# A change to a kernel

A Trainium2 kernel in raw Bass. Each change is traced through the code before it is run; then its result is given, and at the end why.

## The inputs

From the reference program:

~~~python
D_MODEL = 2048
BATCH = 1
SEQ = 256
DEPTH = 1
D_CONV = D_MODEL // 2
CONV_GROUPS = 16
CONV_WIDTH = 3
D_ATTN = D_MODEL - D_CONV
N_HEADS = 8
HEAD_DIM = D_ATTN // N_HEADS
D_MIX = D_CONV + D_ATTN
D_IN = 4 * D_CONV + 4 * D_ATTN
MOBA_BLOCK = 256
MOBA_TOPK = 3
Q_CHUNK = 64
EPS = 1e-6
CTX_LEN = 256
GRID_W = 64
HEAD_DIM_2 = 64
N_Q_HEADS = D_MODEL // (2 * HEAD_DIM_2)
N_KV_HEADS = N_Q_HEADS // 4
ATTN_WIDTH = N_Q_HEADS * HEAD_DIM_2
KV_WIDTH = N_KV_HEADS * HEAD_DIM_2
POOL_WINDOWS = (2, 4, 8, 16)
POOL_GROUPS = len(POOL_WINDOWS)
POOL_WIDTH = D_MODEL - ATTN_WIDTH
POOL_GROUP_DIM = POOL_WIDTH // POOL_GROUPS
MIX_WIDTH = ATTN_WIDTH + POOL_WIDTH
IN_WIDTH = ATTN_WIDTH + 2 * KV_WIDTH + POOL_WIDTH
D_FF = 4 * D_MODEL
WINDOW = 128
BLOCK = 128
ROPE_BASE = 10000.0
N_MOD = 6
NEG_INF = -1e30
_drawn_inputs = setup_inputs
def setup_inputs(seed=0):
    out = dict(first_inputs(seed))
    for name, value in second_inputs(seed + 1).items():
        if name != "x":
            out[name + "_2"] = value
    return out
def setup_inputs(seed=0):
    import zlib
    import numpy as np
    out = dict(_drawn_inputs(seed))
    spreads = {}
    factors = {'ctx_2': 4.045,
     'norm_attn_w_2': 8.0,
     'norm_mlp_w_2': 7.36,
     'attn_sink_2': 8.0,
     'pool_scale_2': 3.065,
     'final_norm_w_2': 2.915}
    for name, (base, spread) in spreads.items():
        noise = np.random.default_rng([zlib.crc32(name.encode()), seed]).standard_normal(out[name].shape)
        drawn = base * np.exp(spread * noise) if base else spread * noise
        out[name] = __import__('jax').numpy.asarray(drawn.astype(out[name].dtype))
    for name, factor in factors.items():
        out[name] = (out[name] * factor).astype(out[name].dtype)
    return out
~~~

## The kernel

This version passes the check below. Parts that the changes do not touch are left out, as marked.

~~~python
from contextlib import ExitStack, contextmanager
import numpy as np
import concourse.bass as bass
from concourse import mybir
ALU = mybir.AluOpType
ACT = mybir.ActivationFunctionType
AX = mybir.AxisListType
F32 = mybir.dt.float32
F32R = mybir.dt.float32r
BF16 = mybir.dt.bfloat16
P = 128
T = 256
D = 2048
KT = D // P
HALF = KT // 2 * P
# ... lines 16 to 19 left out
CONV_TILES = 8
UNITS_IN, UNITS_OUT = 64, 16
UNITS_KV, UNITS_Q, UNITS_U = 8, 8, 8
MLP_GROUPS = 4
U_OUT1 = UNITS_IN
U_KV = U_OUT1 + UNITS_OUT
U_Q = U_KV + UNITS_KV
U_POOL = U_Q + UNITS_Q
U_OUT2 = U_POOL + UNITS_U
# ... lines 29 to 34 stand in the diff
VEC = {}
_at = 0
for _name, _n in (("gain1", 16), ("conv_w", 24), ("conv_gain", 8), ("attn_gain", 8), ("q_gain", 1), ("k_gain", 1),
                  ("norm_attn", 16), ("norm_mlp", 16), ("b_ada", 96), ("pool_scale", 8), ("final", 16),
                  ("c", 16), ("c_ctx", 16)):
    VEC[_name] = _at
    _at += _n
NVEC = _at
ADA_TILES = 96
# ... lines 44 to 46 left out
LAPS = {
    "act q": {"p_turned": 4, "p_copied": 4, "hi_done": 4, "values": 2, "nt_hi": 2, "tile": 2, "es_ready": 2, "probs_ready": 8},
    "act up": {"relu_done": 2, "nt_hi": 2, "hi_done": 4},
    "act down": {"hi_done": 4},
    "act last down": {"hi_done": 4, "sqs": 2, "sq_ready": 2},
    "dve w_out": {"nt_ready": 4, "lo_done": 8, "nt": 4, "inC": 4, "sqs": 4, "sq_added": 4},
    "dve q": {"p_turned": 4, "p_copied2": 4, "rot": 2, "seq": 14, "rope_done": 2, "qr_ready": 2, "nt": 2, "inB": 2, "scores": 8, "negmax_ready": 2, "lo_done": 4, "tile": 2, "probs_scaled": 8},
    "dve w_out_2": {"lo_done": 8, "sqs": 4, "sq_added": 4, "x_hi": 4, "inA": 4},
    "dve up": {"relu_done": 2, "seq": 2, "lo_done": 4, "nt": 2, "inB": 2},
    "dve down": {"seq": 2, "lo_done": 4},
    "dve gate down": {"seq": 4, "lo_done": 8, "gate_taken": 2},
    "dve last down": {"seq": 6, "lo_done": 4, "sqs": 2, "sq_added": 2},
}
class Turns:
    def __init__(self):
        self.base, self.i, self.per, self.local = {}, None, {}, {}
    def value(self, name, back=0):
        v = self.base.get(name, 0) + self.local.get(name, 0) - back
        if self.i is None or not self.per.get(name, 0):
# ... lines 66 to 85 left out
def program(nc, t_in, out):
    with ExitStack() as ctx:
        def sb(name, shape, dt=F32):
            return ctx.enter_context(nc.sbuf_tensor(name, shape, dt))
        def sem(name):
            return ctx.enter_context(nc.semaphore(name))
        resid = sb("resid", [P, KT, T])
        actA_all = sb("actA", [P, KT * WIDE], F32R)
        actA = actA_all[:, 0:KT * 2 * T].rearrange("p (k n) -> p k n", k=KT)
# ... lines 95 to 97 left out
        hi = sb("hi", [P, RING, HALF], F32R)
        lo = sb("lo", [P, RING, HALF], F32R)
        ada_raw = sb("ada_raw", [P, 2, 4, 512])
        vec = sb("vec", [P, NVEC])
# ... lines 102 to 105 left out
        ones = sb("ones", [P, P])
# ... lines 107 to 110 left out
        ss = sb("ss", [P, 12])
# ... lines 112 to 115 left out
        t4 = sb("t4", [P, 4, T])
        sq = sb("sq", [P, 2, T])
        sm = sb("sm", [P, 48])
        W = sb("W", [P, 4096])
# ... lines 120 to 135 left out
        y2 = W[:, 2048:2560].rearrange("p (s t) -> p s t", s=2)
        qr = W[:, 2560:2816]
        t2a, t2b = W[:, 2816:3072], W[:, 3072:3328]
        with nc.sbuf_tensor("x_tok", [P, 2, D], F32) as x_tok, nc.sbuf_tensor("ctx_tok", [P, 2, D], F32) as ctx_tok:
            xg = x_tok[:].rearrange("p a (k t) -> p (a k) t", t=T)
        xsq = W[:].rearrange("p (k t) -> p k t", t=T)
        with nc.sbuf_tensor("mix1", [P, 4, 8, T], F32) as mix1:
            pass
        y_attn, z_attn, y_conv, z_conv = (mix1[:, i] for i in range(4))
        with nc.sbuf_tensor("actC", [P, KT, 2 * T], F32R) as actC:
            pass
        with nc.sbuf_tensor("blk2", [P, 8192], F32) as blk2:
# ... lines 148 to 159 left out
        pool_w = ada_raw[:, 0].rearrange("p k n -> p (k n)").rearrange("p (g k n) -> p g k n", g=4, k=2)
        G = [ctx.enter_context(nc.psum_tensor(f"G{i}", [P, 512], F32)) for i in range(2)]
        ADA = ctx.enter_context(nc.psum_tensor("ADA", [P, 512], F32))
        M = ctx.enter_context(nc.psum_tensor("M", [P, 512], F32))
        S = [ctx.enter_context(nc.psum_tensor(f"S{i}", [P, 512], F32)) for i in range(4)]
        BC = M[:, 0:T]
        SUMS = S[1][:, 3 * P:3 * P + 4]
        ROT = M[:, T:2 * T]
        PART = S[0][:, 3 * P:3 * P + 4]
        CTX_BC = S[3][:, T:2 * T]
        ORDER = (0, 2, 1, 3)
        small_in = sem("small_in")
# ... lines 172 to 178 stand in the diff
        hi_done = sem("hi_done")
        lo_done = sem("lo_done")
        w_used = sem("w_used")
        evac_done = sem("evac_done")
        ada_used = sem("ada_used")
        ada_copied = sem("ada_copied")
        ada_taken, part_summed, part_added = sem("ada_taken"), sem("part_summed"), sem("part_added")
        ada_summed = sem("ada_summed")
        ada_added = sem("ada_added")
# ... lines 188 to 197 left out
        nt_ready = sem("nt_ready")
        nt_hi = sem("nt_hi")
        inA, inB, inC = sem("inA"), sem("inB"), sem("inC")
# ... lines 201 to 216 left out
        out_ready, out_sent = sem("out_ready"), sem("out_sent")
        dve_seq, act_seq = sem("dve_seq"), sem("act_seq")
        block = ctx.enter_context(nc.Block())
        @block.sync
        def _(sp):
            stream, ada_w = t_in["stream"], t_in["w_ada"]
            def place(n):
                unit, half = n // 2, n % 2
                if U_Q <= unit < U_OUT2:
# ... lines 226 to 235 stand in the diff
            sp.dma_start(vec[:], t_in["vec"]).then_inc(vec_in, 16)
            for b in range(4):
                sp.dma_start(resid[:, 4 * b:4 * b + 4, :], t_in["xT"][:, 4 * b:4 * b + 4, :]).then_inc(x_in[b], 16)
                if b == 0:
# ... lines 240 to 255 stand in the diff
                    ada_load(n, 0, ada_used, n)
                elif u == U_OUT1 - 2:
                    ada_load(4 * KT, 0, ada_used, 2 * KT)
                elif u == U_KV - 4:
                    ada_load(4 * KT + 1, 1, ada_taken, 2 * KT)
                weight(2 * u % RING, 2 * u + 8)
                weight((2 * u + 1) % RING, 2 * u + 9)
            e = 2
            for u in range(U_KV, U_OUT2):
# ... lines 265 to 267 left out
                weight(2 * u % RING, 2 * u + 8)
                weight((2 * u + 1) % RING, 2 * u + 9)
            def weights(first, last):
                with sp.Fori(0, 2 * (last - first) // RING) as i:
                    for j in range(RING):
                        weight(j, i * RING + 2 * first + 8 + j)
            def gate_load(k):
                m, g = divmod(k, 4)
                src = ada_w[5 * KT:6 * KT].rearrange("(n m) p (g c) -> m g p n c", m=4, g=4)[m, g]
                if k > 1:
                    sp.wait_ge(gate_taken, 1 * (k - 1))
                sp.dma_start(ada_raw[:, k % 2], src).then_inc(gate_full[k % 2], 16)
            weights(U_OUT2, U_MLP)
            sp.wait_ge(pool_ready, 4)
# ... lines 282 to 295 left out
            for i in range(4):
                sp.wait_ge(out_ready, i + 1)
                sp.dma_start(out[:, 4 * i:4 * i + 4, :], resid[:, 4 * i:4 * i + 4, :]).then_inc(out_sent, 16)
            sp.wait_ge(out_sent, 64)
        def one(i, add=0):
            return slice(i + add, i + add + 1) if isinstance(i, int) else bass.ds(i + add if add else i, 1)
        class At:
            def __init__(self, base, per=0, i=0):
                self.base, self.per, self.i = base, per, i
            def unit(self, j, add=0, times=1):
                v = (self.base + j) * times + add
                return v if isinstance(self.i, int) and not self.i else self.i * (self.per * times) + v
# ... lines 308 to 311 left out
        def _(pool):
            pool.memset(neg_half[:], -0.5).then_inc(const_ready, 1)
            pool.memset(ms[:], 1.0).then_inc(const_ready, 1)
            pool.memset(ss[:], 0.0).then_inc(const_ready, 1)
# ... lines 316 to 324 left out
            pool.memset(W[:, 2816:2818], 0.0).then_inc(pad_ready, 1)
# ... lines 326 to 328 left out
            for s in range(4):
                pool.dma_start(ctx_raw[:, s], t_in["ctxT"][:, s]).then_inc(ctx_full[s], 16)
            with pool.Fori(0, 3) as i:
                for s in range(4):
                    pool.wait_ge(inC, i * 4 + s + 1)
                    pool.dma_start(ctx_raw[:, s:s + 1], t_in["ctxT"][:, bass.ds(i * 4 + 4 + s, 1)]).then_inc(ctx_full[s], 16)
            power(13)
            pool.wait_ge(w_used, 2 * U_KV + 8)
            pool.dma_start(inv_count, t_in["inv_count"]).then_inc(blk2_in, 16)
            pool.dma_start(rope, t_in["rope"]).then_inc(blk2_in, 16)
            pool.dma_start(rot, t_in["rot"]).then_inc(blk2_in, 16)
            pool.dma_start(sinks, t_in["sinks"]).then_inc(blk2_in, 16)
            pool.memset(upad2, 0.0).then_inc(sink_ready, 1)
            pool.wait_ge(ada_used, 2 * KT + KT)
            pool.dma_start(pool_w, t_in["pool_w"]).then_inc(pool_in, 16)
            pool.wait_ge(w_used, 2 * U_OUT2 + 2)
# ... lines 345 to 349 left out
        def _(pe):
            turn = Turns()
            def half_unit(at, j, half, x, ready=None, ready_base=0, extra=0):
                slot = (2 * j + half) % RING
                pe.wait_ge(lo_done, at.unit(j, 1 + half, 2))
                if half == 0 and not (isinstance(at.i, int) and at.base + j < 2):
                    pe.wait_ge(evac_done, at.unit(j, -1))
                bank, wide = G[j % 2][:, 0:T], G[j % 2][:, 0:T + extra]
                for n in range(KT // 2):
                    k = half * KT // 2 + n
                    if ready is not None:
                        pe.wait_ge(ready, ready_base + k + 1)
                    cols = slice(n * P, (n + 1) * P)
                    pe.matmul(wide, hi[:, slot, cols], x[:, k, 0:T + extra], start=(k == 0), stop=False, skip_group_check=True)
                    pe.matmul(wide, lo[:, slot, cols], x[:, k, 0:T + extra], start=False, stop=False, skip_group_check=True)
                    m = pe.matmul(bank, hi[:, slot, cols], x[:, k, T + extra:2 * T + extra], start=False, stop=(k == KT - 1),
                                  skip_group_check=True)
                m.then_inc(w_used, 1)
            def unit(at, j, x, ready=None, ready_base=0, ada=None):
                half_unit(at, j, 0, x, ready, ready_base)
                if ada is not None:
                    if ada % KT == 0 and ada > 0:
                        ada_turn()
                    else:
                        ada_rows(ada)
                half_unit(at, j, 1, x, ready, ready_base)
                if ada is not None and ada % KT == 0 and ada > 0:
                    ada_rows(ada)
            def pair_unit(at, j, x, ready=None, ready_base=0):
                pe.wait_ge(lo_done, at.unit(j, 2, 2))
                pe.wait_ge(evac_done, at.unit(j, -1))
                bank = G[j % 2]
                for k in range(KT):
                    slot, n = (2 * j + k // 8) % RING, k % 8
                    if ready is not None:
                        pe.wait_ge(ready, ready_base + k + 1)
                    cols = slice(n * P, (n + 1) * P)
                    pe.matmul(bank[:], hi[:, slot, cols], x[:, k, :], start=(k == 0), stop=False, skip_group_check=True)
                    m = pe.matmul(bank[:, 0:T], lo[:, slot, cols], x[:, k, 0:T], start=False, stop=(k == KT - 1),
                                  skip_group_check=True)
                    if n == 7:
                        m.then_inc(w_used, 1)
            def ada_rows(n):
                block, k = divmod(n, KT)
                if n == 0:
                    pe.wait_ge(c_ready, 2)
                elif k == 0:
                    pe.wait_ge(ada_added, block)
                slot, load = (0, n + 1) if n < 2 * KT else (n % 2, 2 * KT + (n - 2 * KT) // 2 + 1)
                pe.wait_ge(ada_full[slot], 16 * load)
                for g in range(4):
                    m = pe.matmul(ADA[32 * g:32 * g + 32, :], cpad[:, 4 * (k % 4) + g, 6 - 2 * (k // 4):38 - 2 * (k // 4)], ada_raw[:, slot, g, :],
                                  start=(k == 0), stop=(k == KT - 1), tile_position=(0, 32 * g), skip_group_check=True)
                m.then_inc(ada_used, 1)
            def ada_turn():
                pe.wait_ge(ada_copied, turn.next("block"))
                for m in range(4):
                    x = pe.matmul(ADA[:, 8 * m:8 * m + 8], adas[:, m * P:(m + 1) * P], sel8[:], start=(m == 0), stop=(m == 3),
                                  skip_group_check=True)
                x.then_inc(ada_summed, 1)
            def part_sums(n):
# ... lines 411 to 413 left out
                for m in range(4):
                    x = pe.matmul(PART[:, m:m + 1], part[:, m * P:(m + 1) * P], ones[:, 0:1], start=(m == 0), stop=(m == 3),
                                  skip_group_check=True)
                x.then_inc(part_summed, 1)
            def token_sums(tiles, wait_sq=True):
# ... lines 419 to 421 left out
                if not (isinstance(n, int) and n == 0):
                    pe.wait_ge(sum_taken, n)
                for c, x in enumerate(tiles):
                    m = pe.matmul(SUMS[:, c:c + 1], x, ones[:, 0:1], start=(c == 0), stop=(c == len(tiles) - 1),
                                  skip_group_check=True)
                m.then_inc(sum_ready, 1)
            def broadcast(dst=BC):
                pe.wait_ge(diag_ready, turn.next("norm"))
                pe.matmul(dst, ones[:], diag, start=True, stop=True, skip_group_check=True).then_inc(bc_ready, 1)
            def head_scores():
                pe.wait_ge(qk_ready, turn.next("head"))
                pe.matmul(S[0][:, 0:P], qg[:, 0:P], kn[:, 0:P], start=True, stop=False, skip_group_check=True)
                pe.matmul(S[0][:, 0:P], maskb[:, 0], maskb[:, 1], start=False, stop=False, skip_group_check=True)
                pe.matmul(S[0][:, P:3 * P], qg[:, P:T], kn[:], start=False, stop=False, skip_group_check=True)
                pe.matmul(S[0][:, T:3 * P], maskb[:, 0], maskb[:, 1], start=False, stop=True,
                          skip_group_check=True).then_inc(scores_ready, 1)
# ... lines 438 to 442 left out
                    m = pe.transpose(S[1][:, n * P:(n + 1) * P], P1[:, n * P:(n + 1) * P], ident[:])
                m.then_inc(p_turned, 1)
            def head_values():
                pe.wait_ge(p_copied, turn.value("head"))
                pe.wait_ge(v_copied, turn.value("head"))
                pe.matmul(S[3][:, 0:T], Vt1[:, 0:P], PT1[:, 0:T], start=True, stop=False, skip_group_check=True)
                pe.matmul(S[3][:, P:T], Vt1[:, P:T], PT1[:, T:3 * P], start=False, stop=True,
                          skip_group_check=True).then_inc(head_ready, 1)
# ... lines 451 to 462 stand in the diff
                    broadcast(CTX_BC)
                if prev and h % 2 == 0:
                    part_sums(h // 2 - 1)
                unit(at, 2, actA, ada=2 * h + 1)
                if prev:
                    head_values()
                token_sums(ss0 + ss1)
                unit(at, 3, actA)
                broadcast()
                if prev:
                    token_sums(ss0)
            def conv_body(h):
                at, tail, last = At(4 * h), h == HEADS, h == HEADS + CONV_TILES - 1
                if tail:
                    half_unit(at, 0, 0, actA)
                    ada_turn()
                    half_unit(at, 0, 1, actA)
                    head_scores()
                else:
                    unit(at, 0, actA, ada=2 * h)
                if h == HEADS + 1:
                    token_sums(ss1)
                unit(at, 1, actA)
                if tail:
                    head_turn()
                    ada_rows(2 * h)
                if h == HEADS + 1:
                    broadcast()
                if h % 2 == 0:
                    part_sums(h // 2 - 1)
                unit(at, 2, actA, ada=2 * h + 1)
                if tail:
                    head_values()
                half_unit(at, 3, 0, actA)
                if last:
                    token_sums(ss1)
                half_unit(at, 3, 1, actA)
                if tail:
                    token_sums(ss0)
# ... lines 502 to 518 stand in the diff
            broadcast()
            def out_tiles(n, ks, ready=False):
                at, bank = At(U_OUT1), G[n % 2][:, 0:T]
                for k in ks:
                    if ready:
                        pe.wait_ge(inB, k + 1)
                    slot, cols = (2 * n + k // 8) % RING, slice(k % 8 * P, (k % 8 + 1) * P)
                    pe.matmul(bank, hi[:, slot, cols], actB[:, k, 0:T], start=(k == 0), stop=False, skip_group_check=True)
                    pe.matmul(bank, lo[:, slot, cols], actB[:, k, 0:T], start=False, stop=False, skip_group_check=True)
                    m = pe.matmul(bank, hi[:, slot, cols], actB[:, k, T:2 * T], start=False, stop=(k == KT - 1),
                                  skip_group_check=True)
                return m
            for n in range(2):
                pe.wait_ge(lo_done, 2 * (U_OUT1 + n) + 1)
                pe.wait_ge(evac_done, U_OUT1 + n - 1)
                m = out_tiles(n, range(8), n == 0)
                if n == 0:
                    m.then_inc(w_used, 1)
            for n in range(2):
                pe.wait_ge(lo_done, 2 * (U_OUT1 + n) + 2)
                out_tiles(n, range(8, KT - 1), n == 0)
            out_tiles(0, (KT - 1,), True).then_inc(w_used, 2)
            out_tiles(1, (KT - 1,)).then_inc(w_used, 1)
            for n in range(2, UNITS_OUT):
                unit(At(U_OUT1), n, actB)
# ... lines 544 to 554 left out
            def rotate(y, evacuated):
# ... lines 556 to 559 left out
                pe.matmul(ROT, rot, y, start=True, stop=True, skip_group_check=True).then_inc(rot_ready, 1)
# ... lines 561 to 585 left out
            def tile_scores(s):
                pe.wait_ge(qr_ready, turn.next("tile"))
                for t in range(2):
                    for h in range(2):
                        rows = slice(64 * h, 64 * h + 64)
                        bank = S[2 * h + t]
# ... lines 592 to 594 left out
                for t in range(2):
                    for h in range(2):
                        cols = slice(P, T) if t == 0 else slice(0, P)
                        pe.matmul(S[2 * h + t][:, cols], maskb[:, 0], maskb[:, 2 + t], start=False, stop=True,
                                  skip_group_check=True).then_inc(scores_ready, 1)
# ... lines 600 to 630 left out
            def tiles_of(n, ks, first=False, last=False):
                bank = G[n % 2][:, 0:T]
                for k in ks:
# ... lines 634 to 637 left out
                    slot, cols = 2 * n + k // 8, slice(k % 8 * P, (k % 8 + 1) * P)
                    pe.matmul(bank, hi[:, slot, cols], actB[:, k, 0:T], start=(first and k == ks[0]), stop=False, skip_group_check=True)
                    pe.matmul(bank, lo[:, slot, cols], actB[:, k, 0:T], start=False, stop=False, skip_group_check=True)
                    m = pe.matmul(bank, hi[:, slot, cols], actB[:, k, T:2 * T], start=False, stop=(last and k == ks[-1]),
                                  skip_group_check=True)
# ... lines 643 to 672 left out
            pe.wait_ge(lo_done, at.unit(0, 2, 2))
# ... lines 674 to 678 left out
            pe.wait_ge(lo_done, at.unit(1, 2, 2))
# ... lines 680 to 683 left out
            tiles_of(0, (7,)).then_inc(w_used, 1)
            tiles_of(1, (7,))
            tiles_of(0, (8, 9), last=True).then_inc(w_used, 2)
            tiles_of(1, (8, 9), last=True).then_inc(w_used, 1)
# ... lines 688 to 701 left out
            def gate_sums():
                pe.wait_ge(gate_taken, KT)
                for m in range(KT):
                    x = pe.matmul(S[0][:, m:m + 1], gate_part[:, m * P:(m + 1) * P], ones[:, 0:1], start=(m == 0), stop=(m == KT - 1),
                                  skip_group_check=True)
# ... lines 707 to 735 left out
        def _(act):
            turn = Turns()
            def own(event):
                act.wait_ge(event, turn.next(event.name))
            def copy(dst, src):
                return act.activation(dst, src, ACT.Copy)
            def split(at, j, half=1):
                slot = (2 * j + half) % RING
                act.wait_ge(raw_full[slot], at.loads(j, half) * 16)
                act.wait_ge(w_used, at.unit(j, 1 + half, 2))
                copy(hi[:, slot], raw[:, slot]).then_inc(hi_done, 1)
                own(hi_done)
            def evacuated(at, j):
                act.wait_ge(evac_done, at.unit(j, 1))
            def evacuate(at, j, dst, func=ACT.Copy):
                act.wait_ge(w_used, at.unit(j, 2, 2))
                if not (isinstance(at.i, int) and at.base + j < 1):
                    act.wait_ge(evac_done, at.unit(j))
                act.activation(dst, G[j % 2][:, 0:T], func).then_inc(evac_done, 1)
# ... lines 755 to 759 left out
            def high(dst, src):
                act.wait_ge(nt_ready, turn.next("nt"))
                copy(dst, src).then_inc(nt_hi, 1)
                own(nt_hi)
            def shifted_high(dst, src, shift):
                act.wait_ge(nt_ready, turn.next("nt"))
                act.activation(dst, src, ACT.Identity, bias=shift).then_inc(nt_hi, 1)
                own(nt_hi)
            def part_load(n, row):
                act.wait_ge(ada_taken, n)
                src = t_in["w_ada"][row] if isinstance(row, int) else t_in["w_ada"][bass.ds(row, 1)].rearrange("a p n -> (a p) n")
                act.dma_start(ada_raw[:, 1].rearrange("p k n -> p (k n)"), src).then_inc(ada_full[1], 16)
            def head_probs():
                act.wait_ge(negmax_ready, turn.next("head"))
                act.activation(P1[:, 0:P], S[0][:, 0:P], ACT.Exp, bias=sm[:, 2:3], scale=sm[:, 4:5], accum_out=sm[:, 6:7])
                act.activation(P1[:, P:3 * P], S[0][:, P:3 * P], ACT.Exp, bias=sm[:, 3:4], scale=sm[:, 5:6],
                               accum_out=sm[:, 7:8]).then_inc(probs_ready, 1)
# ... lines 777 to 784 left out
            def sums_used():
                n = turn.value("sum")
                if not (isinstance(n, int) and n == 0):
                    act.wait_ge(sum_ready, n)
                turn.next("sum")
            def head_out(dst):
# ... lines 791 to 794 left out
                act.activation(sq[:, 0], S[3][:, 0:T], ACT.Square).then_inc(sq_ready, 1)
                own(sq_ready)
            def head_body(n, prev):
# ... lines 798 to 801 left out
                if prev is not None:
# ... lines 803 to 805 left out
                if prev is not None:
                    head_probs()
                split(at, 1, 0)
                evacuate(at, 1, yk)
                split(at, 1)
                if prev is not None:
                    head_copies()
                evacuated(at, 1)
                sums_used()
# ... lines 815 to 825 stand in the diff
                    act.wait_ge(z_used, turn.value("z_exp"))
                evacuate(at, 3, yz)
                split(at, 3)
                act.activation(ze, yz, ACT.Exp, scale=-1.0).then_inc(z_exp, 1)
                own(z_exp)
            def conv_body(n, tail, i, block=None):
                at = At(4 * n)
                y = y_conv[:, 0:1] if tail else y_conv[:, i:i + 1]
                if block is not None:
# ... lines 835 to 843 left out
                if i in (2, 3):
                    b = 4 * (i - 2)
                    high(actB[:, b:b + 4, 0:T], z_attn[:, b:b + 4])
# ... lines 847 to 858 left out
                act.activation(sq[:, 1:2], y, ACT.Square).then_inc(sq_ready, 1)
# ... lines 860 to 869 left out
                act.activation(ze, yz, ACT.Exp, scale=-1.0).then_inc(z_exp, 1)
                own(z_exp)
                if last:
                    high(actB[:, 8:12, 0:T], z_conv[:, 0:4])
                    high(actB[:, 12:15, 0:T], z_conv[:, 4:7])
                    split(at, 3)
                    high(actB[:, 15:16, 0:T], t4[:, 3:4])
            act.wait_ge(const_ready, 4)
            act.activation(sm[:, 40:44], neg_half[:], ACT.Exp).then_inc(table_ready, 1)
            act.wait_ge(table_ready, 1)
            act.wait_ge(vec_in, 16)
            cc = VEC["c"]
            act.activation(sm[:, 0:32], vec[:, cc:cc + 32], ACT.Exp, scale=-1.0).then_inc(c_exp, 1)
            own(c_exp)
            for b in range(4):
# ... lines 885 to 901 stand in the diff
            conv_body(8, True, None, 0)
            for n in range(9, 16):
                conv_body(n, False, n - 8)
            def square(at, j, src):
                n = turn.next("sqs")
                evacuated(at, j)
                act.wait_ge(sq_added, n)
                act.activation(src[0], src[1], ACT.Square).then_inc(sq_ready, 1)
                own(sq_ready)
            def out_body(at, i, ctx_too):
                for j in range(4):
                    u = slice(i * 4 + j, i * 4 + j + 1) if isinstance(i, int) else bass.ds(i * 4 + j, 1)
                    split(at, j, 0)
                    split(at, j)
                    if ctx_too:
                        shifted_high(actC[:, u, 0:T], t4[:, 3:4], adav[:, 1, u])
                    if not ctx_too:
                        evacuated(at, j)
                        act.activation(actU[:, u, 0:T], resid[:, u], ACT.Copy, scale=scale_m[:, u]).then_inc(x_hi, 1)
                        own(x_hi)
                    square(at, j, (sq[:, j % 2:j % 2 + 1], resid[:, u]))
# ... lines 923 to 952 left out
            def pool_high(i):
                for m in range(2):
                    act.wait_ge(pool_taken, 2 * i + m + 1)
                    copy(actB[:, 8 + 2 * (3 - i) + m, 0:T], t4[:, m]).then_inc(nt_hi, 1)
# ... lines 957 to 965 left out
            for s in range(8):
# ... lines 967 to 982 left out
                for c in ORDER:
                    act.activation(probs[:, c], S[c][:], ACT.Exp, bias=sm[:, 8 + c:9 + c], scale=HD2 ** -0.5,
                                   accum_out=sm[:, 20 + c:21 + c]).then_inc(probs_ready, 1)
# ... lines 986 to 1001 left out
            act.wait_ge(w_used, 2 * U_OUT2)
# ... lines 1003 to 1006 left out
            for g in range(MLP_GROUPS):
                base = U_MLP + 2 * KT * g
                with turn.lap(act, 8, "act up") as i:
                    for j in range(2):
# ... lines 1011 to 1015 left out
                        act.activation(t4[:, j], scaled[:, j], ACT.Relu, bias=sm[:, 40 + j:41 + j]).then_inc(relu_done, 1)
                        own(relu_done)
                        act.activation(actB[:, bass.ds(i * 2 + j, 1), 0:T], t4[:, j:j + 1], ACT.Square).then_inc(nt_hi, 1)
# ... lines 1019 to 1030 left out
        def _(dve):
            turn = Turns()
            turn.base[sq_added.name] = 2
            def own(event):
                dve.wait_ge(event, turn.next(event.name))
            BC3 = BC.rearrange("p (a t) -> p a t", a=1)
            CTX_BC3 = CTX_BC.rearrange("p (a t) -> p a t", a=1)
            def seq(ins):
                ins.then_inc(dve_seq, 1)
                dve.wait_ge(dve_seq, turn.next("seq"))
            def tt(dst, a, b, op):
                return dve.tensor_tensor(dst, a, b, op)
            def split(at, j, half=1):
                slot = (2 * j + half) % RING
                dve.wait_ge(hi_done, at.unit(j, 5 + half, 2))
                tt(lo[:, slot], raw[:, slot], hi[:, slot], ALU.subtract).then_inc(lo_done, 1)
                own(lo_done)
            def summed(at, j):
                dve.wait_ge(w_used, at.unit(j, 2, 2))
                dve.wait_ge(evac_done, at.unit(j))
                return G[j % 2][:, 0:T].rearrange("p (a t) -> p a t", a=1)
            def evacuated(at, j):
                dve.wait_ge(evac_done, at.unit(j, 1))
            def low(dst_hi, dst_lo, src, done, tiles=1):
                dve.wait_ge(nt_hi, turn.next("nt"))
                tt(dst_lo, src, dst_hi, ALU.subtract).then_inc(done, tiles)
                for _ in range(tiles):
                    n = turn.next(done.name)
                dve.wait_ge(done, n)
# ... lines 1060 to 1063 left out
            def diagonal(cols):
                dve.wait_ge(rstd_ready, turn.next("norm"))
                for t in range(2):
                    ins = dve.tensor_scalar(diag[:, t * P:(t + 1) * P], ident[:], rr[:, cols + t:cols + t + 1], None, ALU.mult)
                ins.then_inc(diag_ready, 1)
# ... lines 1069 to 1072 left out
            def take_sums(dst, src, add=True):
                dve.wait_ge(sum_ready, turn.next("sum"))
                if add:
                    tt(dst, dst, src, ALU.add).then_inc(sum_taken, 1)
# ... lines 1077 to 1080 left out
            def norm_tiles(first, n, gain, shift, src=resid):
                for k in range(first, first + n):
                    ins = dve.scalar_tensor_tensor(t4[:, k % 4], src[:, k], gain(k), BC, ALU.mult, ALU.mult)
                    ins.then_inc(nt_ready, 1)
# ... lines 1085 to 1090 left out
            def col(name, k=0, n=1):
                a = VEC[name]
                return vec[:, a + k:a + k + n] if isinstance(k, int) else vec[:, bass.ds(k + a, n)]
# ... lines 1094 to 1099 left out
            def ada_add(n, block):
                dve.wait_ge(ada_summed, n + 1)
                both = ADA[:, 0:32].rearrange("p (g m r) -> p r m g", m=4, r=2)
                tiles = slice(block * KT, (block + 1) * KT)
                for r in range(2):
                    ins = tt(adav[:, r, tiles].rearrange("p (m g) -> p m g", m=4), both[:, r],
                             col("b_ada", block * KT, KT).rearrange("p (m g) -> p m g", m=4), ALU.add)
                ins.then_inc(ada_added, 1)
                own(ada_added)
            def part_take(n):
                if n % 4 == 0 and n:
                    dve.wait_ge(part_summed, n // 4)
                dve.wait_ge(ada_full[1], 16 * (n + 1))
# ... lines 1113 to 1122 left out
            def part_add(n):
                dve.wait_ge(part_summed, n + 1)
                at = 2 * KT + 4 * n
                tt(adav[:, 0, at:at + 4], PART, col("b_ada", at, 4), ALU.add).then_inc(part_added, 1)
# ... lines 1127 to 1141 left out
            def head_body(n):
                at, prev, h = At(4 * n), n > 0, slice(n, n + 1)
# ... lines 1144 to 1165 left out
                dve.scalar_tensor_tensor(kn, yk, col("k_gain"), BC, ALU.mult, ALU.mult).then_inc(qk_ready, 1)
# ... lines 1167 to 1173 left out
            def normed(tiles, z, n):
                bc = BC3.to_broadcast([P, n, T])
                tt(z[:, tiles], z[:, tiles], bc, ALU.mult).then_inc(nt_ready, 1)
                own(nt_ready)
            def conv_body(j):
# ... lines 1179 to 1192 left out
                if tail:
                    dve.wait_ge(pad_ready, 1)
                tt(upad[:, 2:2 + T], yk, yq, ALU.mult)
                w = VEC["conv_w"]
                seq(dve.tensor_copy(cw, vec[:, w + 3 * j:w + 3 * j + 3]))
# ... lines 1198 to 1200 left out
                if j == 1:
                    take_sums(ss[:, 6:8], SUMS[:, 0:2])
# ... lines 1203 to 1209 left out
                tt(y, qg.rearrange("p (a t) -> p a t", a=1), yv.rearrange("p (a t) -> p a t", a=1), ALU.mult).then_inc(x_new, 1)
# ... lines 1211 to 1218 left out
                seq(dve.scalar_tensor_tensor(z_conv[:, j], y_conv[:, j], col("conv_gain", j), z_conv[:, j], ALU.mult, ALU.mult))
                if tail:
                    take_sums(ss[:, 4:6], SUMS[:, 0:2])
                    attended(HEADS - 1)
                    mean_square(ss[:, 4:6], HEADS * HD1)
                    diagonal(0)
                else:
                    take_sums(ss[:, 6:8], SUMS[:, 0:2])
                if j in (1, 2):
                    if j == 1:
                        dve.wait_ge(bc_ready, turn.value("norm"))
# ... lines 1230 to 1245 stand in the diff
            seq(dve.reciprocal(sm[:, 0:32], sm[:, 0:32]))
# ... lines 1247 to 1274 stand in the diff
            mean_square(ss[:, 2:4], D)
            diagonal(0)
            for n in range(1, HEADS):
                head_body(n)
            for n in range(CONV_TILES):
                conv_body(n)
            at = At(4 * HEADS + 4 * (CONV_TILES - 1))
            take_sums(ss[:, 6:8], SUMS[:, 0:2])
            dve.wait_ge(sum_taken, turn.value("sum"))
            mean_square(ss[:, 6:8], CONV_TILES * P)
            diagonal(0)
            dve.wait_ge(bc_ready, turn.value("norm"))
            normed(slice(0, 4), z_conv, 4)
            normed(slice(4, 7), z_conv, 3)
            dve.scalar_tensor_tensor(t4[:, 1], y_conv[:, 7], col("conv_gain", 7), BC, ALU.mult, ALU.mult)
            low(actB[:, 8:12, 0:T], actB[:, 8:12, T:2 * T], z_conv[:, 0:4], inB, 4)
            low(actB[:, 12:15, 0:T], actB[:, 12:15, T:2 * T], z_conv[:, 4:7], inB, 3)
            split(at, 3)
            silu(t4[:, 2:3])
            dve.wait_ge(z_used, turn.value("z"))
            tt(t4[:, 3:4], t4[:, 2:3], t4[:, 1:2], ALU.mult).then_inc(nt_ready, 1)
            own(nt_ready)
            def add_squares(s):
                dve.wait_ge(sq_ready, turn.next("sqs") + 2 * HEADS + CONV_TILES)
                tt(sqsum[:], sqsum[:], sq[:, s], ALU.add).then_inc(sq_added, 1)
                own(sq_added)
            def modulation_ready():
                ada_add(1, 1)
                for r in range(2):
                    dve.scalar_tensor_tensor(scale_a[:, r], adav[:, r, SC_A:SC_A + KT], 1.0, col("norm_attn", 0, KT), ALU.add,
                                             ALU.mult).then_inc(scale_ready, 1)
                    own(scale_ready)
            def out_lap(at, i, first=False):
                for j in range(4):
                    u = bass.ds(i * 4 + j, 1) if not isinstance(i, int) else slice(i * 4 + j, i * 4 + j + 1)
# ... lines 1310 to 1316 left out
                    tt(resid[:, u], resid[:, u], summed(at, j), ALU.add).then_inc(evac_done, 1)
                    dve.wait_ge(ctx_full[j], i * 16 + 16)
                    dve.scalar_tensor_tensor(t4[:, 3:4], ctx_raw[:, j:j + 1], scale_a[:, 1, u], CTX_BC3, ALU.mult,
                                             ALU.mult).then_inc(nt_ready, 1)
# ... lines 1321 to 1333 left out
            def scaled_rope(y, dst, done=None):
                dve.wait_ge(rot_ready, turn.next("rot"))
                seq(tt(t2b, y, rope[:, 0], ALU.mult))
                tt(t2a, ROT, rope[:, 1], ALU.mult).then_inc(rope_done, 1)
                own(rope_done)
                dve.wait_ge(rope_done, turn.value("rot"))
                ins = tt(dst, t2a, t2b, ALU.add)
                if done is not None:
                    ins.then_inc(done, 1)
# ... lines 1343 to 1355 left out
            def tile_softmax(s):
                for c in ORDER:
                    dve.wait_ge(scores_ready, turn.next("scores") + HEADS)
                    ins = dve.reduce_max(sm[:, c:c + 1], S[c][:], AX.X)
# ... lines 1360 to 1372 left out
            def window(i):
# ... lines 1374 to 1377 left out
                for m in range(2):
# ... lines 1379 to 1387 left out
                    ins = tt(pooled[:, m], other[:, 0:T], upad2[:, m, inner], ALU.subtract)
                    if m == 0:
                        seq(ins)
                ins.then_inc(pooled_ready, 1)
# ... lines 1392 to 1451 left out
            with turn.lap(dve, 4, "dve w_out_2") as i:
                at = At(U_OUT2, 4, i)
                for j in range(4):
                    u = bass.ds(i * 4 + j, 1)
                    split(at, j, 0)
                    dve.scalar_tensor_tensor(resid[:, u], summed(at, j), adav[:, 0, bass.ds(i * 4 + G_A + j, 1)],
                                             resid[:, u], ALU.mult, ALU.add).then_inc(evac_done, 1)
                    split(at, j)
                    dve.wait_ge(x_hi, turn.next("x_hi"))
                    dve.scalar_tensor_tensor(actU[:, u, T + 2:], resid[:, u], scale_m[:, u], actU[:, u, 0:T], ALU.mult,
                                             ALU.subtract).then_inc(inA, 1)
# ... lines 1463 to 1471 left out
            for g in range(MLP_GROUPS):
                base = U_MLP + 2 * KT * g
                with turn.lap(dve, 8, "dve up") as i:
                    for j in range(2):
# ... lines 1476 to 1479 left out
                        tt(scaled[:, j], G[j % 2][:, 0:T], rstd_bc, ALU.mult).then_inc(evac_done, 1)
# ... lines 1481 to 1484 left out
                def down(at, j, u, splits, gate, final=None, last=False):
# ... lines 1486 to 1490 left out
                    if gate is None:
                        seq(tt(acc[:, u], acc[:, u], summed(at, j), ALU.add))
                        tt(acc[:, u], acc[:, u], second, ALU.add).then_inc(evac_done, 1)
# ... lines 1494 to 1504 left out
                if g < 2:
                    if g == 0:
                        dve.wait_ge(gate_zero, 1)
                    with turn.lap(dve, 4, "dve gate down") as i:
                        for j in range(4):
                            down(At(base + KT, 4, i), j, bass.ds(i * 4 + j, 1), True, None)
                            if j % 2:
                                slot = j // 2
                                dve.wait_ge(gate_full[slot], i * 16 + 16 * (4 * g + 1))
# ... lines 1514 to 1538 left out
            for b in range(4):
                tiles = slice(4 * b, 4 * b + 4)
                tt(resid[:, tiles], resid[:, tiles], BC3.to_broadcast([P, 4, T]), ALU.mult).then_inc(out_ready, 1)
# ... lines 1542 to 1574 left out
def kernel(**inputs):
# ... lines 1576 to 1597 left out
    w_ada = a["w_ada_2"][0].reshape(4, 4, P, 24, 512).transpose(3, 0, 2, 1, 4).reshape(96, P, D)
    conv_w = a["conv_w"][0].reshape(3, 8, P).transpose(2, 1, 0).reshape(P, 24)
    vec = np.concatenate([_tiles(a["norm_gain"][0]), conv_w, _tiles(a["conv_out_gain"][0]), _tiles(a["attn_out_gain"][0]),
# ... lines 1601 to 1623 left out
~~~

## The check

Each version is built for the chip and then run in the instruction-level simulator with its race detector on. The run must end, and the outputs must be finite and agree with the reference within bounds. A version can fail by a data race, a semaphore race, a deadlock, NaN or inf, wrong values, a read of memory that it has not written, or a refusal by the build. The simulator fills memory that was never written with NaN and refuses most reads of bytes that still belong to an earlier tile.

## Change 1, to the kernel above

~~~diff
--- before.py
+++ after.py
@@ -29,6 +29,8 @@
 U_MLP = U_OUT2 + UNITS_OUT
 UNITS = U_MLP + MLP_GROUPS * 2 * KT
 RING = 4
+FIRST = (0, 2, 1, 3)
+XGROUPS = ((0, 2), (2, 2), (4, 4), (8, 4), (12, 4))
 WINDOWS = (2, 4, 8, 16)
 PAD = 8
 WIDE = 2 * T + 2
@@ -172,7 +174,8 @@
         vec_in, mask_in, ctxtok_in, pool_in, blk2_in = (
             sem(n) for n in ("vec_in", "mask_in", "ctxtok_in", "pool_in", "blk2_in"))
         x_in = [sem(f"x_in{b}") for b in range(4)]
-        xsq_ready, x_summed, pad_ready, table_ready = (sem(n) for n in ("xsq_ready", "x_summed", "pad_ready", "table_ready"))
+        xsq_ready, xsq_added, x_summed, xg_ready, pad_ready, table_ready = (sem(n) for n in (
+            "xsq_ready", "xsq_added", "x_summed", "xg_ready", "pad_ready", "table_ready"))
         raw_full = [sem(f"raw_full{i}") for i in range(RING)]
         ada_full = [sem(f"ada_full{i}") for i in range(2)]
         ctx_full = [sem(f"ctx_full{i}") for i in range(4)]
@@ -226,10 +229,11 @@
                     s = (unit - U_Q) // 2
                     unit = U_Q + s if (unit - U_Q) % 2 == 0 else U_POOL + 2 * (3 - s // 2) + s % 2
                 return 2 * unit + half
-            def weight(slot, n, first=False):
+            def weight(slot, n, first=False, free=None):
                 row = place(n) if isinstance(n, int) else sp.snap(n)
                 if not first:
-                    free = n - 3 if isinstance(n, int) else sp.snap(n - 3)
+                    if free is None:
+                        free = n - 3 if isinstance(n, int) else sp.snap(n - 3)
                     sp.wait_ge(lo_done, free)
                 src = stream[row] if isinstance(row, int) else stream[bass.ds(row, 1)].rearrange("a p n -> (a p) n")
                 sp.dma_start(raw[:, slot, :], src).then_inc(raw_full[slot], 16)
@@ -240,16 +244,17 @@
                     sp.dma_start(ones[:], t_in["ones"]).then_inc(small_in, 16)
             sp.dma_start(ident[:], t_in["ident"]).then_inc(small_in, 16)
             for s in range(RING):
-                weight(s, s, first=True)
+                weight(FIRST[s], FIRST[s], first=True)
             sp.dma_start(maskb[:], t_in["masks"]).then_inc(mask_in, 16)
-            sp.dma_start(ctx_tok[:], t_in["ctx_tok"]).then_inc(ctxtok_in, 16)
             def ada_load(row, slot, event=None, value=0):
                 if event is not None:
                     sp.wait_ge(event, value)
                 sp.dma_start(ada_raw[:, slot].rearrange("p k n -> p (k n)"), ada_w[row]).then_inc(ada_full[slot], 16)
-            for n in range(RING, 2 * RING):
-                weight(n % RING, n)
             ada_load(0, 0)
+            for i, n in enumerate(FIRST):
+                weight(n, RING + n, free=i + 1)
+                if i == 1:
+                    sp.dma_start(ctx_tok[:], t_in["ctx_tok"]).then_inc(ctxtok_in, 16)
             for u in range(U_KV):
                 n = u // 2 + 1
                 if u < U_OUT1 - 2 and u % 2 == 0:
@@ -451,12 +456,39 @@
             ss0 = [sq[:, 0, 0:P], sq[:, 0, P:T]]
             ss1 = [sq[:, 1, 0:P], sq[:, 1, P:T]]
             ssum = [sqsum[:, 0:P], sqsum[:, P:T]]
+            def first_tiles(n, ks, ready=False):
+                bank = G[n][:, 0:T]
+                for k in ks:
+                    if ready:
+                        pe.wait_ge(inA, k + 1)
+                    slot, cols = 2 * n + k // 8, slice(k % 8 * P, (k % 8 + 1) * P)
+                    pe.matmul(bank, hi[:, slot, cols], actA[:, k, 0:T], start=(k == 0), stop=False, skip_group_check=True)
+                    pe.matmul(bank, lo[:, slot, cols], actA[:, k, 0:T], start=False, stop=False, skip_group_check=True)
+                    m = pe.matmul(bank, hi[:, slot, cols], actA[:, k, T:2 * T], start=False, stop=(k == KT - 1),
+                                  skip_group_check=True)
+                return m
+            def first_units():
+                for b in range(4):
+                    if b in (0, 2):
+                        pe.wait_ge(lo_done, 2 if b == 0 else 4)
+                    ks = range(4 * b, 4 * b + 4)
+                    if b < 3:
+                        m = first_tiles(0, ks, True)
+                        if b == 1:
+                            m.then_inc(w_used, 1)
+                        first_tiles(1, ks)
+                        if b == 2:
+                            ada_rows(0)
+                first_tiles(0, ks, True).then_inc(w_used, 2)
+                first_tiles(1, ks).then_inc(w_used, 1)
             def head_body(h):
                 at, prev = At(4 * h), h > 0
-                unit(at, 0, actA, None if prev else inA, ada=2 * h)
                 if prev:
+                    unit(at, 0, actA, ada=2 * h)
                     head_scores()
-                unit(at, 1, actA)
+                    unit(at, 1, actA)
+                else:
+                    first_units()
                 if prev:
                     head_turn()
                 if h == 1:
@@ -502,17 +534,19 @@
                 elif not last:
                     token_sums(ss1)
             pe.wait_ge(small_in, 32)
-            for k in range(KT):
-                if k % 4 == 0:
-                    pe.wait_ge(xsq_ready, k // 4 + 1)
+            for b in range(4):
+                pe.wait_ge(xsq_added, b + 1)
                 for t in range(2):
-                    m = pe.matmul(SUMS[:, t:t + 1], xsq[:, k, t * P:(t + 1) * P], ones[:, 0:1], start=(k == 0 and t == 0),
-                                  stop=(k == KT - 1 and t == 1), skip_group_check=True)
+                    m = pe.matmul(SUMS[:, t:t + 1], t4[:, b, t * P:(t + 1) * P], ones[:, 0:1], start=(b == 0 and t == 0),
+                                  stop=(b == 3 and t == 1), skip_group_check=True)
             m.then_inc(x_summed, 1)
             broadcast()
             pe.wait_ge(mask_in, 16)
+            broadcast()
             for h in range(HEADS):
                 head_body(h)
+                if h == 0:
+                    pe.wait_ge(mask_in, 16)
             for h in range(CONV_TILES):
                 conv_body(HEADS + h)
             ada_turn()
@@ -815,11 +849,15 @@
                 act.activation(sq[:, 0], yq, ACT.Square)
                 act.activation(sq[:, 1], yk, ACT.Square).then_inc(sq_ready, 1)
                 own(sq_ready)
+                if not n:
+                    ctx_squares(0)
                 split(at, 2, 0)
                 evacuate(at, 2, yv)
                 split(at, 2)
                 if prev is not None:
                     head_out(prev)
+                else:
+                    ctx_squares(1)
                 split(at, 3, 0)
                 part_load(2 * n + 1, 2 * KT + 2 * n + 1)
                 if prev is not None:
@@ -885,17 +923,28 @@
                 act.wait_ge(x_in[b], 16)
                 act.activation(xsq[:, 4 * b:4 * b + 4], resid[:, 4 * b:4 * b + 4, :], ACT.Square).then_inc(xsq_ready, 1)
                 own(xsq_ready)
-            for n in range(RING):
+            def hi_first(n):
                 act.wait_ge(raw_full[n], 16)
                 copy(hi[:, n], raw[:, n]).then_inc(hi_done, 1)
                 own(hi_done)
-            for b in range(4):
-                high(actA[:, 4 * b:4 * b + 4, 0:T], xg[:, 4 * b:4 * b + 4])
-            act.wait_ge(ctxtok_in, 16)
-            for t in range(2):
-                act.activation(W[:, 0:D], ctx_tok[:, t], ACT.Square, accum_out=ss[:, 2 + t:3 + t]).then_inc(act_seq, 1)
+            hi_first(0)
+            hi_first(2)
+            for k in range(12, KT):
+                ins = act.activation(xg[:, k], resid[:, k], ACT.Copy, scale=vec[:, VEC["gain1"] + k:VEC["gain1"] + k + 1])
+            ins.then_inc(xg_ready, 1)
+            own(xg_ready)
+            for a, n in XGROUPS[:3]:
+                high(actA[:, a:a + n, 0:T], xg[:, a:a + n])
+            hi_first(1)
+            high(actA[:, 8:12, 0:T], xg[:, 8:12])
+            hi_first(3)
+            high(actA[:, 12:16, 0:T], xg[:, 12:16])
+            act.dma_start(ada_raw[:, 1].rearrange("p k n -> p (k n)"), t_in["w_ada"][2 * KT]).then_inc(ada_full[1], 16)
+            def ctx_squares(t):
+                if t == 0:
+                    act.wait_ge(ctxtok_in, 16)
+                act.activation(ctx_tok[:, t], ctx_tok[:, t], ACT.Square, accum_out=ss[:, 2 + t:3 + t]).then_inc(act_seq, 1)
                 act.wait_ge(act_seq, turn.next("seq"))
-            act.dma_start(ada_raw[:, 1].rearrange("p k n -> p (k n)"), t_in["w_ada"][2 * KT]).then_inc(ada_full[1], 16)
             head_body(0, None)
             for n in range(1, HEADS):
                 head_body(n, y_attn[:, n - 1:n])
@@ -1230,16 +1279,26 @@
                     normed(slice(4 * j - 4, 4 * j), z_attn, 4)
                 part_take(2 * n + 1)
             def lo_first(n):
-                dve.wait_ge(hi_done, n + 1)
+                dve.wait_ge(hi_done, FIRST.index(n) + 1)
                 tt(lo[:, n], raw[:, n], hi[:, n], ALU.subtract).then_inc(lo_done, 1)
                 own(lo_done)
-            def x_normed(b):
-                tiles = slice(4 * b, 4 * b + 4)
-                tt(xg[:, tiles], xg[:, tiles], BC3.to_broadcast([P, 4, T]), ALU.mult).then_inc(nt_ready, 1)
+            def x_gain(b):
+                dve.wait_ge(x_in[b], 16)
+                for k in range(4 * b, 4 * b + 4):
+                    ins = dve.tensor_scalar(xg[:, k], resid[:, k], col("gain1", k), None, ALU.mult)
+                return ins
+            def x_squares(b):
+                dve.wait_ge(xsq_ready, b + 1)
+                dve.reduce_sum(t4[:, b], xsq[:, 4 * b:4 * b + 4].rearrange("p k t -> p t k"), AX.X).then_inc(xsq_added, 1)
+            def x_normed(g):
+                a, n = XGROUPS[g]
+                tiles = slice(a, a + n)
+                tt(xg[:, tiles], xg[:, tiles], BC3.to_broadcast([P, n, T]), ALU.mult).then_inc(nt_ready, 1)
                 own(nt_ready)
-            def x_low(b):
-                tiles = slice(4 * b, 4 * b + 4)
-                low(actA[:, tiles, 0:T], actA[:, tiles, T:2 * T], xg[:, tiles], inA, 4)
+            def x_low(g):
+                a, n = XGROUPS[g]
+                tiles = slice(a, a + n)
+                low(actA[:, tiles, 0:T], actA[:, tiles, T:2 * T], xg[:, tiles], inA, n)
             dve.wait_ge(const_ready, 4)
             dve.wait_ge(c_exp, 1)
             seq(dve.tensor_scalar(sm[:, 0:32], sm[:, 0:32], 1.0, None, ALU.add))
@@ -1247,28 +1306,33 @@
             for r in range(2):
                 tt(cpad[:, :, 6 + r], col("c", KT * r, KT), sm[:, KT * r:KT * (r + 1)], ALU.mult).then_inc(c_ready, 1)
                 own(c_ready)
-            for b in range(4):
-                dve.wait_ge(x_in[b], 16)
-                for k in range(4 * b, 4 * b + 4):
-                    ins = dve.tensor_scalar(xg[:, k], resid[:, k], col("gain1", k), None, ALU.mult)
-            seq(ins)
+            for b in range(2):
+                x_gain(b)
+                x_squares(b)
+            x_squares(2)
+            x_squares(3)
+            dve.wait_ge(xsq_added, 4)
+            seq(x_gain(2))
             dve.wait_ge(x_summed, 1)
             mean_square(SUMS[:, 0:2], D)
-            lo_first(0)
             dve.wait_ge(small_in, 32)
             diagonal(0)
-            lo_first(1)
+            lo_first(0)
             dve.wait_ge(bc_ready, 1)
             x_normed(0)
             x_normed(1)
             x_low(0)
+            lo_first(2)
             x_low(1)
             x_normed(2)
             x_normed(3)
             x_low(2)
+            lo_first(1)
+            dve.wait_ge(xg_ready, 1)
+            x_normed(4)
             x_low(3)
-            lo_first(2)
             lo_first(3)
+            x_low(4)
             dve.reduce_sum(sel8[:], ident[:].rearrange("p (g c) -> p c g", g=4)[:, 0:8], AX.X)
             head_body(0)
             dve.wait_ge(act_seq, 2)
~~~

### Trace

1. Hunks in order.
   - Constants: adds FIRST = (0,2,1,3) and XGROUPS, tiles 0-1, 2-3, 4-7, 8-11, 12-15.
   - Semaphores: adds `xsq_added` and `xg_ready`.
   - SP `weight`: adds an optional `free` threshold on `lo_done`.
   - SP loads: the first four weights and the next four go in FIRST order; `ada_load(0, 0)` and the `ctx_tok` load move.
   - PE: adds `first_tiles`/`first_units` (G[0], G[1], `inA`, `w_used`), and head 0 uses them.
   - PE start: SUMS come from `t4` after `xsq_added`; one `broadcast()` is added after the `mask_in` wait; a second `mask_in` wait follows head 0.
   - ACT `head_body`: `ctx_squares(0)` and `ctx_squares(1)` are placed inside head 0.
   - ACT start: `hi_first` order 0, 2, 1, 3; xg tiles 12-15 are made on ACT; five `high` groups.
   - DVE helpers: `lo_first` threshold, `x_gain`, `x_squares`, grouped `x_normed`/`x_low`.
   - DVE start: a new sequence of these helpers.

2. Do the FIRST indices agree? ACT raises `hi_done` for slots 0, 2, 1, 3 as 1, 2, 3, 4. `lo_first(n)` waits `FIRST.index(n) + 1`: slot 0 waits 1, slot 2 waits 2, slot 1 waits 3, slot 3 waits 4. DVE runs `lo_first` in the order 0, 2, 1, 3, so `lo_done` 1..4 frees those slots. SP's `weight(n, RING + n, free=i + 1)` reloads slot 0 at 1, slot 2 at 2, slot 1 at 3, slot 3 at 4. Each raw slot is overwritten only after its subtraction has completed.

3. Sums of x. ACT writes `xsq[:, 4b:4b+4]` and raises `xsq_ready` to b+1. DVE waits for that and reduces over k into `t4[:, b]`, [P,256] fp32 in SBUF, from a 3-D view with k innermost, which is a free-axis reduction. `xsq_added` reaches b+1, and PE waits for exactly this before reading `t4[:, b]`. SUMS opens with start at b=0, t=0 and the remaining writes fall in the same bank without start, on other columns or adding to columns already set, so t=0 and t=1 columns sum properly. `x_summed` is 1 afterwards. The Pool memset of `W[:, 2816:2818]` lies inside xsq tile 11; what it waits for is left out.

4. xg. DVE writes tiles 0-7, then 8-11, and `seq(x_gain(2))` waits for the last of them. ACT writes 12-15 from `resid` after all four `x_in` waits and after `vec_in`; `ins.then_inc(xg_ready, 1)` marks the last. DVE's `x_normed(4)` follows `dve.wait_ge(xg_ready, 1)`. The overwrite of these tiles is ordered.

5. Could ACT and DVE lock in the new sequence? DVE: `x_normed(0)`, `x_normed(1)` bring `nt_ready` to 2; `x_low(0)` needs `nt_hi` 1. `lo_first(2)` needs `hi_done` 2, already done before any `high`. `x_low(1)` needs `nt_hi` 2. Then `nt_ready` is 4, ACT's third `high` gives 3, and `x_low(2)` passes. ACT's `hi_first(1)` gives `hi_done` 3, `lo_first(1)` passes, `nt_ready` becomes 5, ACT's fourth `high` gives 4 for `x_low(3)`. `hi_first(3)` gives 4 for `lo_first(3)`, and the fifth `high` serves `x_low(4)`. `inA` reaches 2+2+4+4+4 = 16. These two engines finish without needing a matmul beyond the first broadcast.

6. PE before head 0. The printed result of the hunk is
   `m.then_inc(x_summed, 1)`, `broadcast()`, `pe.wait_ge(mask_in, 16)`, `broadcast()`, then the head loop. The hunk header (17 old lines, 19 new) agrees with both broadcasts being present: the first is context, the second is added. `broadcast` executes `pe.wait_ge(diag_ready, turn.next("norm"))`. The first call waits for 1, the second for 2. Who raises `diag_ready` to 2?

7. DVE's `diagonal(0)` ends with `ins.then_inc(diag_ready, 1)`. Before `head_body(0)` there is one call, after `mean_square(SUMS[:, 0:2], D)`, giving 1. The next printed call is after head 0: `dve.wait_ge(act_seq, 2)`, `mean_square(ss[:, 2:4], D)`, `diagonal(0)`. A diagonal inside head 0 stands in left-out lines. It feeds the broadcast that precedes `dve.scalar_tensor_tensor(kn, yk, ..., BC, ...)`, which normalises head 0's k; its statistics come from `token_sums(ss0 + ss1)` over `sq`, that is from squares of yq and yk.

8. Can that diagonal be reached while PE stands at the second broadcast? yq and yk are evacuated from G[0] and G[1]. ACT's `evacuate(at, 1, yk)` waits `act.wait_ge(w_used, at.unit(j, 2, 2))`, which is 4 for unit 1, and unit 0 needs 2. In the new code `w_used` is raised first by `first_tiles(0, ks, True)` at b=1 in `first_units`, on PE after the second broadcast. At that time `w_used` is 0. The token sums are also PE instructions inside `head_body(0)`, behind the same wait.

9. Can the context norm supply it instead? It needs `act_seq` 2. `ctx_squares(0)` and `ctx_squares(1)` are now in ACT's head 0, after the evacuation of yk and the `own(sq_ready)`, so ACT stops at a `w_used` wait before them. Even ignoring that, DVE reaches this diagonal only after all of `head_body(0)`, which takes evacuated units. Pool's rstd for norm 2 needs a mean from DVE. No source of `diag_ready` 2 remains.

10. Was the count meant for an added DVE diagonal? The DVE hunk keeps one `diagonal(0)` before `head_body(0)`. In the old code the order matched: x broadcast 1, head 0's closing `broadcast()` 2, `broadcast(CTX_BC)` in head 1 as 3, against DVE's x, head 0, context diagonals. The added call has no partner.

11. Remaining places. `first_units` waits `lo_done` 2 for slots 0 and 2 and 4 for slots 1 and 3, and raises `w_used` 1, 3, 4 in total; ACT's four-unit waits fit. `ctx_squares` writes in place over `ctx_tok` after `ctxtok_in`, whose load is issued at i == 1 and needs `lo_done` 2, so it arrives. The repeated `mask_in` wait is harmless. None of these is met before the stall.

12. Forecast. Every schedule leads PE to `diag_ready` >= 2 with the value 1; ACT then waits for `w_used` and DVE waits for head 0's results. The start-up accesses before it are ordered as traced. A deadlock is expected first, in head 0.

Verdict before the run: it deadlocks (chance of passing: 3 in 100).

### Result

The version deadlocked.

~~~text
DeadlockException: Deadlock detected!
simulate(): machine quiescent with 12 timeline(s) still parked — deadlock:
  Core 0: ACT waits for PE, PE waits for DVE, DVE waits for ACT.
  The program has branches, so an instruction said to be still to come may never run.
  Core 0: ACT is stuck at I-9115 (Activation, kernel.py:775): w_used (Sem128) is 0 and must be >= 1. PE I-1144 (Matmult, kernel.py:467) would add 1, but comes 37 instructions after I-1099, where PE is stuck; 264 more instructions would add to it.
  Core 0: PE is stuck at I-1099 (Matmult, kernel.py:435): diag_ready (Sem146) is 1 and must be >= 2. DVE I-11953 (TensorScalarPtr, kernel.py:1116) would add 1, but comes 22 instructions after I-11919, where DVE is stuck; 13 more instructions would add to it.
  Core 0: DVE is stuck at I-11919 (TensorTensor, kernel.py:1091): hi_done (Sem126) is 4 and must be >= 5. ACT I-9115 (Activation, kernel.py:775) would add 1, but ACT is stuck at it; 271 more instructions would add to it.
  Core 0: SP is stuck at I-75 (DMACopy, kernel.py:252): ada_used (Sem130) is 0 and must be >= 1. PE I-1191 (Matmult, kernel.py:406) would add 1, but comes 79 instructions after I-1099, where PE is stuck;
~~~

## Trying a fix

Steps 6 to 10 found this: the second `broadcast()` is PE's stop at `diag_ready` 1, needed 2. ACT's `w_used` 0 and DVE's `hi_done` 4, needed 5, follow from it. The added call has no diagonal of its own, so it has to go; the first stays.

~~~diff
--- before.py
+++ after.py
@@ -543,5 +543,4 @@
             broadcast()
             pe.wait_ge(mask_in, 16)
-            broadcast()
             for h in range(HEADS):
                 head_body(h)
~~~

With one start-up broadcast, the x, head 0 and context diagonals again meet PE's waits for 1, 2 and 3, and `first_units` can raise `w_used` to 1, 3 and 4. The early `mask_in` wait stays; its load needs no compute. The risk is a fault that the stall hid in the new `first_units` order, the in-place `ctx_squares` or the reuse of `t4`; the printed waits cover these, so a pass is likely. Chance of passing: 90 in 100.

The patched version passed the check.

The run confirms that one start-up broadcast lets every wait be met; it was not run on a chip. The patch cures the fault, but keeps the early `mask_in` wait, which the change's later wait after head 0 makes unneeded: PE still holds head 0 for the masks. By the printed code, deleting that line too would complete the move. The forecast's head 0 diagonal rests on left-out lines; the pass bears it out, though no hunk was tested alone.

## Why change 1 failed

The rule is from the code: a wait for a count not yet reached, when the increments still missing all lie behind that wait, never ends. Before the change each start-up call of `broadcast()` had one DVE diagonal to answer it. A chip would hang as well, since its engines follow the same semaphores; the Trainium skill's "Debugging Trainium Hangs" names unsatisfiable waits as a cause. That is not run.

The trace in hindsight. The forecast before the first run was right, and steps 6 to 8 decided it. Step 8 cited a later ACT wait, in `evacuate(at, 1, yk)`; the message shows ACT held at an earlier `w_used` wait, in the same cycle. Step 12 had DVE waiting for head 0's results; the message shows it held at `hi_done` 4, needed 5, which is a wait for ACT's next weight copy. Step 7's diagonal inside head 0 and step 9's rstd on Pool rested on left-out lines; the message confirms that the next `diag_ready` increment lies behind DVE's stall. The patched version passed with the start-up order of steps 2 to 5 and the `first_units` counts and `ctx_squares` accesses of step 11 in place, so for the simulator they hold together. It also kept both `mask_in` waits, which bears out step 11 on the repeated one. The trace named no second fault, and none appeared.

To carry over. When a sequence is rewritten and the calls on one engine of a helper with a running wait count change, pair each of its calls with the producer's increment and check that this increment does not depend on work behind the wait.
